# A change to a kernel

A Trainium2 kernel in Tile for eight cores. Each change is traced through the code before it is run; then its result is given, and at the end why.

## The inputs

From the reference program:

~~~python
D_MODEL = 1024
BATCH = 1
SEQ = 128
DEPTH = 4
DEC_BATCH = 1
DEC_SEQ = 512
PAST_LEN = 128
GRID_W = 64
N_MIXERS = 3
N_HEADS = 16
N_KV_HEADS = 4
HEAD_DIM = D_MODEL // N_HEADS
Q_PER_KV = N_HEADS // N_KV_HEADS
QKV_DIM = (N_HEADS + 2 * N_KV_HEADS) * HEAD_DIM
WINDOW = 128
BLOCK = 128
ROPE_THETA = 10000.0
POOL_WINDOWS = (2, 4, 8, 16)
N_POOL_GROUPS = 4
POOL_GROUP_DIM = D_MODEL // N_POOL_GROUPS
N_FFT_GROUPS = 4
FFT_GROUP_DIM = D_MODEL // N_FFT_GROUPS
D_FF = ((8 * D_MODEL // 3 + 127) // 128) * 128
CONV_W = 3
EPS = 1e-6
NEG_INF = -1e30
N_ATTN_LAYERS = (DEPTH + 2) // 3
N_POOL_LAYERS = (DEPTH + 1) // 3
N_FFT_LAYERS = DEPTH // 3
kernel_name = 'hybrid_diffusion_prefix_trunk_step'
_drawn_inputs = setup_float32
def setup_float32(seed: int = 0) -> dict:
    key = jax.random.key(0)
    ks = jax.random.split(key, 24)
    def nrm(k, shape, scale=1.0):
        return jax.random.normal(k, shape, jnp.float32) * scale
    cache_shape = (DEC_BATCH, N_ATTN_LAYERS, PAST_LEN, N_KV_HEADS, HEAD_DIM)
    return {
        'x_prompt': nrm(ks[0], (BATCH, SEQ, D_MODEL)),
        'x_sample': nrm(ks[1], (DEC_BATCH, DEC_SEQ, D_MODEL)),
        'cache_k': nrm(ks[2], cache_shape),
        'cache_v': nrm(ks[3], cache_shape),
        'c': nrm(ks[4], (DEC_BATCH, D_MODEL)),
        'c_ctx': nrm(ks[5], (D_MODEL,)),
        'norm_mix': 1.0 + nrm(ks[6], (DEPTH, D_MODEL), 0.1),
        'norm_ffn': 1.0 + nrm(ks[7], (DEPTH, D_MODEL), 0.1),
        'ada_w': nrm(ks[8], (DEPTH, D_MODEL, 6 * D_MODEL), 0.5 * D_MODEL ** -0.5),
        'ada_b': nrm(ks[9], (DEPTH, 6 * D_MODEL), 0.02),
        'attn_w_qkv': nrm(ks[10], (N_ATTN_LAYERS, D_MODEL, QKV_DIM), D_MODEL ** -0.5),
        'attn_q_norm': 1.0 + nrm(ks[11], (N_ATTN_LAYERS, HEAD_DIM), 0.1),
        'attn_k_norm': 1.0 + nrm(ks[12], (N_ATTN_LAYERS, HEAD_DIM), 0.1),
        'attn_sink': nrm(ks[13], (N_ATTN_LAYERS, N_HEADS)),
        'attn_w_o': nrm(ks[14], (N_ATTN_LAYERS, N_HEADS * HEAD_DIM, D_MODEL), (N_HEADS * HEAD_DIM) ** -0.5),
        'pool_w': nrm(ks[15], (N_POOL_LAYERS, N_POOL_GROUPS, POOL_GROUP_DIM, POOL_GROUP_DIM), POOL_GROUP_DIM ** -0.5),
        'pool_scale': 1.0 + nrm(ks[16], (N_POOL_LAYERS, D_MODEL), 0.1),
        'fnet_w': nrm(ks[17], (N_FFT_LAYERS, D_MODEL, D_MODEL), D_MODEL ** -0.5),
        'ffn_w_in': nrm(ks[18], (DEPTH, D_MODEL, 2 * D_FF), D_MODEL ** -0.5),
        'ffn_conv_w': nrm(ks[19], (DEPTH, CONV_W, 2 * D_FF), CONV_W ** -0.5),
        'ffn_conv_b': nrm(ks[20], (DEPTH, 2 * D_FF), 0.02),
        'ffn_w_out': nrm(ks[21], (DEPTH, D_FF, D_MODEL), D_FF ** -0.5),
    }
def setup_float32(seed=0):
    import zlib
    import numpy as np
    out = dict(_drawn_inputs(seed))
    spreads = {}
    factors = {'cache_k': 3.174, 'attn_q_norm': 8.0, 'attn_sink': 8.0, 'ffn_conv_b': 5.079}
    for name, (base, spread) in spreads.items():
        noise = np.random.default_rng([zlib.crc32(name.encode()), seed]).standard_normal(out[name].shape)
        drawn = base * np.exp(spread * noise) if base else spread * noise
        out[name] = __import__('jax').numpy.asarray(drawn.astype(out[name].dtype))
    for name, factor in factors.items():
        out[name] = (out[name] * factor).astype(out[name].dtype)
    return out
def setup_inputs():
    return {k: jnp.asarray(v).astype(jnp.bfloat16) for k, v in setup_float32(0).items()}
~~~

## The kernel

This version passes the check below. Parts that the changes do not touch are left out, as marked.

~~~python
import math
import numpy as np
import ml_dtypes
from concourse import mybir, bass
M8 = ("core_a", "core_b", "hbm")
ALU = mybir.AluOpType
ACT = mybir.ActivationFunctionType
AX = mybir.AxisListType
BF = mybir.dt.bfloat16
F32 = mybir.dt.float32
I32 = mybir.dt.int32
EPS = 1e-6
P = 128
CH = [(256, 0), (256, 0), (128, 1)]
KIND = [0, 1, 2, 0]
def input_shard_spec():
    return {
        "x_prompt": (None, None, M8),
        "x_sample": (None, None, M8),
        "norm_mix": (None, M8),
        "norm_ffn": (None, M8),
        "ada_w": (None, None, M8),
# ... lines 23 to 29 left out
def _bf(a):
    return np.ascontiguousarray(np.asarray(a, np.float32).astype(ml_dtypes.bfloat16))
def _tables():
# ... lines 33 to 45 left out
    rope = np.tile(np.stack([cos, sin], 0).reshape(2, 4, 128, 1, 64), (1, 1, 1, 3, 1))
# ... lines 47 to 67 left out
    def dft(L, s):
        a = 2 * np.pi * ((np.arange(L)[:, None] * np.arange(L)[None, :]) % L) / L
        return np.cos(a) * s, np.sin(a) * s
# ... lines 71 to 80 left out
def kernel(tc, ins, outs):
    nc = tc.nc
    V, S, G, T, SP = nc.vector, nc.scalar, nc.gpsimd, nc.tensor, nc.sync
    groups = [list(range(8))]
    tabs = {k: nc.inline_tensor(v, name="tab_" + k) for k, v in _tables().items()}
# ... lines 86 to 89 left out
    with st:
# ... lines 91 to 96 left out
        def ps(shape, dt, tag, bufs):
            return pp.tile(shape, dt, name="ps_" + tag, tag=tag, bufs=bufs)
        def after(inst, mark):
            if mark is not None:
                tc.add_manual_dep(inst.ins, mark.ins.name, mybir.DependencyInfo(mybir.DependencyClass.Sync, mybir.DependencyReason.DATA), reason="pace loads")
        def load(out, in_, mark=None):
            after(SP.dma_start(out=out, in_=in_), mark)
        ident = cp.tile([P, P], BF, name="ident")
        rows = cp.tile([64, P], BF, name="rows")
        scr = cp.tile([P, 8], F32, name="scr")
        V.memset(scr[:, bass.ds(pidv, 1)], 0.0)
        S.dma_start(out=rows[0:8, :], in_=ins["c"].rearrange("b (k p) -> (b k) p", p=P))
        S.dma_start(out=rows[8:16, :], in_=ins["c_ctx"].rearrange("(k p) -> k p", p=P))
        S.dma_start(out=ident[:], in_=tabs["ident"][:, :])
        S.dma_start(out=rows[16:40, :], in_=ins["ada_b"].rearrange("l (t p) -> (l t) p", p=P))
        S.dma_start(out=rows[40:44, :], in_=ins["norm_mix"][:, :])
        S.dma_start(out=rows[44:48, :], in_=ins["norm_ffn"][:, :])
        G.dma_start(out=rows[48:49, :], in_=ins["pool_scale"][:, :])
        adaw = {}
        def load_ada(l, mark=None):
            t = wp.tile([P, 8, 768], BF, name="adaw", tag="adaw", bufs=1)
            src = ins["ada_w"][l].rearrange("(k p) c -> p k c", p=P)
            w = 4 if l else 2
            for h in range(0, 8, w):
                load(t[:, h:h + w], src[:, h:h + w], mark)
            adaw[l] = t
        load_ada(0)
        xin = cp.tile([P, 5, P], BF, name="xin")
# ... lines 125 to 128 left out
        def load_qkv(j, mark=None):
            t = wq1 if j == 1 else cp.tile([P, 8, 256], BF, name=f"wqkv{j}")
# ... lines 131 to 135 left out
        def load_wo(j, mark=None):
            t = cp.tile([P, 8, P], BF, name=f"wo{j}")
            load(t[:], ins["attn_w_o"][j].rearrange("(k p) c -> p k c", p=P), mark)
            wo[j] = t
        load_qkv(0)
        masks = cp.tile([P, 2, P], BF, name="masks")
        wq1 = cp.tile([P, 8, 256], BF, name="wqkv1")
        rope = wq1[:].rearrange("p k c -> p (k c)")[:, 0:1536].rearrange("p (a f) -> p a f", a=2)
        identf = cp.tile([P, P], F32, name="identf")
        sink = cp.tile([P, 2, 16], BF, name="sink")
        gqk = cp.tile([P, 2, 2, 64], BF, name="gqk")
        ckin = cp.tile([P, 2, 2, 64], BF, name="ckin")
        cv = cp.tile([P, 2, 64], BF, name="cv")
        cw = cp.tile([32, 384], BF, name="cw")
        V.memset(cw[:], 0.0)
        def load_rope(mark):
            load(gqk[:, :, 0, :], ins["attn_q_norm"].rearrange("j d -> (j d)").partition_broadcast(P).rearrange("p (j d) -> p j d", j=2), mark)
            load(gqk[:, :, 1, :], ins["attn_k_norm"].rearrange("j d -> (j d)").partition_broadcast(P).rearrange("p (j d) -> p j d", j=2), mark)
            load(rope, tabs["rope"][:, :, :], mark)
        def load_small(mark):
            load(masks[:], tabs["masks"][:, :, :], mark)
            load(sink[:], ins["attn_sink"].rearrange("j h -> (j h)").partition_broadcast(P).rearrange("p (j h) -> p j h", j=2), mark)
            for j in range(2):
                load(ckin[:, j, 0, :].unsqueeze(1), ins["cache_k"][0, j][:, bass.ds(pid // 2, 1), :], mark)
                load(cv[:, j, :].unsqueeze(1), ins["cache_v"][0, j][:, bass.ds(pid // 2, 1), :], mark)
            load(identf[:], tabs["identf"][:, :], mark)
        def load_conv(mark):
            for h in range(2):
                load(cw[12 * h:12 * h + 12, 0:352], ins["ffn_conv_w"].rearrange("l t c -> (l t) c")[:, bass.ds(pid * 352 + 2816 * h, 352)], mark)
                load(cw[24 + 4 * h:28 + 4 * h, 0:352], ins["ffn_conv_b"][:, bass.ds(pid * 352 + 2816 * h, 352)], mark)
        win, wout = {}, {}
        winb = [cp.tile([P, 8, 2, 384], BF, name=f"win{i}") for i in range(2)]
        for a in winb:
            G.memset(a[:, :, :, 352:384], 0.0)
        def load_ffn(l, mark=None):
            a = winb[l % 2]
            src = ins["ffn_w_in"][l].rearrange("(k p) c -> p k c", p=P)
            for h in range(2):
                load(a[:, :, h, 0:352], src[:, :, bass.ds(pid * 352 + 2816 * h, 352)], mark)
            b = wp.tile([P, 3, 1024], BF, name="wout", tag="wout")
            load(b[:, 0:2, :], ins["ffn_w_out"][l][0:256].rearrange("(k p) c -> p k c", p=P), mark)
            load(b[0:96, 2, :], ins["ffn_w_out"][l][256:352], mark)
            win[l] = a
            wout[l] = b
        pw = cp.tile([P, 2, P], BF, name="pw")
        onehot = cp.tile([P, 8], F32, name="onehot")
        pm = cp.tile([P, 2048 + 128], BF, name="pm")
        Wp = cp.tile([P, 8, P], BF, name="Wp")
        def load_pool(mark):
            load(pw[:], ins["pool_w"][0, 0].rearrange("(k p) c -> p k c", p=P), mark)
            load(onehot[:], tabs["onehot"][bass.ds(pid * 128, 128), :], mark)
            load(pm[:], tabs["pm"][bass.ds(pid * 128, 128), :], mark)
        def prep_pool():
            for k in range(8):
                V.tensor_scalar(out=Wp[:, k, :], in0=pw[:, k % 2, :], scalar1=onehot[:, k:k + 1], scalar2=None, op0=ALU.mult)
        fw = cp.tile([P, 8, P], BF, name="fw")
        dftD = cp.tile([P, 2, 2, 256], BF, name="dftD")
        dftL = cp.tile([P, 4096 + 256], BF, name="dftL")
        def load_fft(mark):
            load(fw[:], ins["fnet_w"][0].rearrange("(k p) c -> p k c", p=P), mark)
            load(dftD[:].rearrange("p a b c -> p (a b c)"), tabs["dftD"][:, :], mark)
            load(dftL[:, 0:2048], tabs["dftL"][:, 0:2048], mark)
            load(dftL[:, 2048:], tabs["dftL"][:, 2048:], mark)
        ones = cp.tile([P, 1], BF, name="ones")
        V.memset(ones[:], 1.0 / 1024)
        onesb = cp.tile([P, P], BF, name="onesb")
        V.memset(onesb[:], 1.0)
        NT = [n // P for n, _ in CH]
        WID = [n + 2 * (n // P) for n, _ in CH]
        Hb = [[cp.tile([P, 8, WID[c] // 2], F32, name=f"H{g}_{c}") for c in range(3)] for g in range(2)]
        Ob = [cp.tile([P, 8, CH[c][0]], BF, name=f"O{c}") for c in range(3)]
        Zb = [cp.tile([P, 8, CH[c][0]], BF, name=f"Z{c}") for c in range(3)]
        Mb = cp.tile([P, 4, 8, 12], F32, name="Mb")
        KV = [cp.tile([P, 8, 128], BF, name="KV")] * 2
# ... lines 210 to 213 left out
        def bcast(dst, src, **kw):
            s = cc.sems[sem_i[0]]
            sem_i[0] += 1
            inc = cc.remote_dma_broadcast_einops(dst, src, remote_sem=s, **kw)
            cc.wait_inc(s, inc, acquire=[dst])
            return cc.last_trigger
        pt = ps([P, 64], BF, "tp", 1)
        T.transpose(pt[:, 0:49], rows[0:49, :], ident[0:49, 0:49])
        cols = cp.tile([P, 64], F32, name="cols")
        V.tensor_copy(cols[:, 0:49], pt[:, 0:49])
        csil = cp.tile([P, 8, 2], BF, name="csil")
        S.activation(out=csil[:].rearrange("p k c -> p c k"), in_=cols[:, 0:16].rearrange("p (c k) -> p c k", c=2), func=ACT.Silu)
        adab = cols[:, 16:40].rearrange("p (l t) -> p l t", l=4)
        own = {}
        trig = {}
        def ada(l):
            ms = sp.tile([P, 6, 2], F32, name="ms", tag="ms")
            for h in range(2):
                pa = ps([P, 6, 2], F32, "mm", 3)
                for t in range(6):
                    for k in range(4):
                        T.matmul(pa[:, t, :], lhsT=adaw[l][:, 4 * h + k, t * P:(t + 1) * P], rhs=csil[:, 4 * h + k, :], start=(k == 0), stop=(k == 3))
                V.tensor_tensor(out=ms[:], in0=pa[:], in1=(ms[:] if h else adab[:, l, :].unsqueeze(2).broadcast_to([P, 6, 2])), op=ALU.add)
            trig[l] = bcast(Mb[:, l], ms[:].rearrange("p t c -> p (t c)"), repeat="R p f -> S p R f")
            yield
        def ada_own(l):
            mv = Mb[:, l].rearrange("p r (t c) -> p (r t) c", c=2).rearrange("p (m j) c -> p m j c", m=6)
            o = cp.tile([P, 6, 2], F32, name=f"own{l}")
            V.tensor_copy(o[:].unsqueeze(2), mv[:, :, bass.ds(pidv, 1), :])
            gs = cp.tile([P, 2, 2], F32, name=f"gs{l}")
            for w in range(2):
                V.scalar_tensor_tensor(out=gs[:, w, :], in0=o[:, 3 * w + 1, :], scalar=1.0, in1=cols[:, 40 + 4 * w + l:41 + 4 * w + l].broadcast_to([P, 2]), op0=ALU.add, op1=ALU.mult)
            sh = cp.tile([P, 2, 8, 2], BF, name=f"sh{l}")
            own[l] = (o, gs, sh)
        def ada_shift(l):
            mv = Mb[:, l].rearrange("p r (t c) -> p (r t) c", c=2).rearrange("p (m j) c -> p m j c", m=6)
            V.tensor_copy(own[l][2][:], mv[:, 0::3, :, :])
        for _ in ada(0):
            pass
        xc = [cp.tile([P, n], F32, name=f"x{c}") for c, (n, _) in enumerate(CH)]
        load_rope(trig[0])
        sq0 = []
        pq0 = ps([P, 8], F32, "sc", 4)
        for c in range(3):
            for i in range(NT[c]):
                t = 2 * c + i
                pt = ps([P, P], BF, "mm", 3)
                T.transpose(pt[:], xin[:, t, :], ident[:])
                (V.tensor_copy if i == 0 else S.copy)(xc[c][:, i * P:(i + 1) * P], pt[:])
            sq = kp.tile([P, CH[c][0]], BF, name=f"sq{c}", tag=f"sq{c}")
            S.activation(out=sq[:], in_=xc[c][:], func=ACT.Square)
            sq0.append(sq)
        for c in range(3):
            for i in range(NT[c]):
                T.matmul(pq0[:, 2 * c + i:2 * c + i + 1], lhsT=sq0[c][:, i * P:(i + 1) * P], rhs=ones[:], start=True, stop=True)
        gq8 = cp.tile([P, 2, 192], BF, name="gq8")
        cg = cp.tile([P, 2, 4, 192], BF, name="cg")
        sg_ = cp.tile([P, 2, 4, 192], BF, name="sg_")
        def prep_rope(j):
            g3 = gq8[:, j, :].rearrange("p (h d) -> p h d", h=3)
            V.tensor_copy(g3[:, 0:2, :], gqk[:, j, 0, :].unsqueeze(1).broadcast_to([P, 2, 64]))
            V.tensor_scalar(out=g3[:, 2, :], in0=gqk[:, j, 1, :], scalar1=8.0, scalar2=None, op0=ALU.mult)
            g4 = gq8[:, j, :].rearrange("p (g s e) -> p g s e", s=2, e=16)
            gw = sp.tile([P, 192], BF, name="gw", tag="gw")
            w4 = gw[:].rearrange("p (g s e) -> p g s e", s=2, e=16)
            for s_ in range(2):
                V.tensor_copy(w4[:, :, s_, :], g4[:, :, 1 - s_, :])
            V.tensor_tensor(out=cg[:, j], in0=rope[:, 0].rearrange("p (t f) -> p t f", t=4), in1=gq8[:, j, :].unsqueeze(1).broadcast_to([P, 4, 192]), op=ALU.mult)
            V.tensor_tensor(out=sg_[:, j], in0=rope[:, 1].rearrange("p (t f) -> p t f", t=4), in1=gw[:].unsqueeze(1).broadcast_to([P, 4, 192]), op=ALU.mult)
        sinks = cp.tile([P, 2, 2], F32, name="sinks")
        nsink = cp.tile([P, 2, 2], F32, name="nsink")
        ckT = cp.tile([P, 2, P], BF, name="ckT")
        def prep_attn():
            V.tensor_copy(sinks[:].unsqueeze(2), sink[:].rearrange("p j (k t) -> p j k t", t=2)[:, :, bass.ds(pidv, 1), :])
            V.tensor_scalar(out=nsink[:], in0=sinks[:], scalar1=-1.0, scalar2=None, op0=ALU.mult)
            for j in range(2):
                G.tensor_copy(ckin[:, j, 1, :], ckin[:, j, 0, :])
                pt = ps([P, P], BF, "tp", 1)
                T.transpose(pt[:], ckin[:, j].rearrange("p a d -> p (a d)"), ident[:])
                V.tensor_copy(ckT[:, j, :], pt[:])
        convc = cp.tile([P, 3, 32], F32, name="convc")
        convs = cp.tile([P, 3, 8], F32, name="convs")
        def prep_conv():
            for t in range(3):
                pt = ps([P, 32], BF, "tp", 1)
                T.transpose(pt[:], cw[:, t * P:(t + 1) * P], ident[0:32, 0:32])
                V.tensor_copy(convc[:, t, :], pt[:])
            V.tensor_reduce(out=convs[:], in_=convc[:, :, 0:24].rearrange("p t (g k) -> p t g k", k=3), axis=AX.X, op=ALU.add)
        ffc = {}
        def prep_ffn(l):
            sh = own[l][2]
            pw_ = ps([P, 6, 2], F32, "tp", 1)
            for mt in range(3):
                for h in range(2):
                    for k in range(8):
                        T.matmul(pw_[:, 2 * mt + h, :], lhsT=win[l][:, k, h, mt * P:(mt + 1) * P], rhs=sh[:, 1, k, :], start=(k == 0), stop=(k == 7))
            pad = kp.tile([P, 6, 2], BF, name="pad", tag="pad")
            V.tensor_scalar(out=pad[:], in0=pw_[:], scalar1=-1.0, scalar2=None, op0=ALU.mult)
            cb = kp.tile([P, 6, 2], F32, name="cb", tag="cb")
            cvv = convs[:].rearrange("p t (h l) -> p t h l", h=2)[:, :, :, l].unsqueeze(3).broadcast_to([P, 3, 2, 2])
            cbb = convc[:, :, 24:32].rearrange("p t (h l) -> p t h l", h=2)[:, :, :, l].unsqueeze(3).broadcast_to([P, 3, 2, 2])
            c4 = cb[:].rearrange("p (t h) c -> p t h c", h=2)
            V.tensor_tensor(out=c4, in0=pw_[:].rearrange("p (t h) c -> p t h c", h=2), in1=cvv, op=ALU.mult)
            V.tensor_tensor(out=c4, in0=c4, in1=cbb, op=ALU.add)
            ffc[l] = (pad, cb, dgs[l])
        dgs = {}
        def prep_dg(l, mt):
            if mt == 0:
                dgs[l] = kp.tile([P, 6, 3, P], BF, name="dg", tag="dg", bufs=1)
            for h in range(2):
                for i in range(3):
                    q = 12 * h + 3 * l + i
                    V.tensor_scalar(out=dgs[l][:, 2 * mt + h, i, :], in0=ident[:], scalar1=convc[:, mt, q:q + 1], scalar2=None, op0=ALU.mult)
        bias = {}
        def prep_bias(l, j, conds=(0, 1)):
            sh = own[l][2]
            for cd in conds:
                pb = ps([P, 256], F32, "sc", 4)
                for k in range(8):
                    T.matmul(pb[:], lhsT=sh[:, 0, k, cd:cd + 1].broadcast_to([P, P]), rhs=wqkv[j][:, k, :], start=(k == 0), stop=(k == 7))
                b = kp.tile([P, 256], F32, name="qb", tag=f"rb{cd}", bufs=1)
                V.tensor_copy(b[:], pb[:])
                bias[j, cd] = b
                yield
        Wcs = cp.tile([P, 8, 256], BF, name="Wcs")
        def prep_fft():
            fv = fw[:].rearrange("p (g j) c -> p g j c", j=2)
            wv = Wcs[:].rearrange("p (g t) c -> p g t c", t=2)
            for ct in range(2):
                for s_ in range(2):
                    pf = ps([P, 4, P], F32, "sc", 4)
                    for jt in range(2):
                        T.matmul(pf[:], lhsT=dftD[:, jt, s_, ct * P:(ct + 1) * P], rhs=fv[:, :, jt, :], start=(jt == 0), stop=(jt == 1))
                    V.tensor_copy(wv[:, :, ct, s_ * P:(s_ + 1) * P], pf[:])
                    yield
        fsv = cp.tile([P, 2], F32, name="fsv")
        def prep_fsv(l):
            pv = ps([P, 2], F32, "tp", 1)
            for k in range(8):
                T.matmul(pv[:], lhsT=Wcs[:, k, 0:P], rhs=own[l][2][:, 0, k, :], start=(k == 0), stop=(k == 7))
            yield
            for cd, L in ((0, 512), (1, 128)):
                V.tensor_scalar(out=fsv[:, cd:cd + 1], in0=pv[:, cd:cd + 1], scalar1=math.sqrt(L / 256), scalar2=None, op0=ALU.mult)
        bg = []
        def fill(n):
            while n > 0 and bg:
                try:
                    next(bg[0])
                    n -= 1
                except StopIteration:
                    bg.pop(0)
        def drain():
            while bg:
                fill(1)
        mhalf = cp.tile([P, 8], F32, name="mhalf")
        V.memset(mhalf[:], -0.5)
        def rsqrt(out, v, w):
            G.tensor_tensor(out=out, in0=v, in1=mhalf[:, 0:w], op=ALU.pow)
# ... lines 372 to 374 left out
        def send_a(l, w, c):
            n, cd = CH[c]
            hf = kp.tile([P, WID[c] // 2], F32, name=f"hs{c}", tag=f"hs{c}")
            sq = kp.tile([P, n], BF, name=f"sq{c}", tag=f"sq{c}")
            S.activation(out=sq[:], in_=xc[c][:], func=ACT.Square)
            V.tensor_scalar(out=hf[:].bitcast(BF)[:, 0:n], in0=xc[c][:], scalar1=own[l][1][:, w, cd:cd + 1], scalar2=None, op0=ALU.mult)
            pend[c] = (hf, sq)
        def send_b(c):
            n, cd = CH[c]
            hf, sq = pend[c]
            g = gen[c]
            gen[c] ^= 1
            pq = ps([P, 2], F32, "tp", 1)
            for i in range(NT[c]):
                T.matmul(pq[:, i:i + 1], lhsT=sq[:, i * P:(i + 1) * P], rhs=ones[:], start=True, stop=True)
            V.tensor_scalar(out=hf[:, n // 2:], in0=pq[:, 0:NT[c]], scalar1=EPS / 8, scalar2=None, op0=ALU.add)
            cur[c] = Hb[g][c]
            return bcast(Hb[g][c][:], hf[:], repeat="R p f -> S p R f")
        def recv(c):
            n = CH[c][0]
            Hf = cur[c]
            v = sp.tile([P, NT[c]], F32, name="ssv", tag=f"ssv{c}")
            V.tensor_reduce(out=v[:], in_=Hf[:, :, n // 2:].rearrange("p r t -> p t r"), axis=AX.X, op=ALU.add)
            r = sp.tile([P, NT[c]], F32, name="rr", tag=f"rr{c}")
            rsqrt(r[:], v[:], NT[c])
            return Hf[:].bitcast(BF), r
        def add_x(c, psum, gain):
            V.scalar_tensor_tensor(out=xc[c][:], in0=psum, scalar=gain, in1=xc[c][:], op0=ALU.mult, op1=ALU.add)
        qkT, vt, ys = {}, {}, {}
        def qkv_mm(j, c, H):
            pq = ps([P, NT[c], 256], F32, "mm", 3)
            for i in range(NT[c]):
                for k in range(8):
                    T.matmul(pq[:, i, :], lhsT=H[:, k, i * P:(i + 1) * P], rhs=wqkv[j][:, k, :], start=(k == 0), stop=(k == 7))
            return pq
        class Post:
            def __init__(self, j, c, pqs, r):
                self.j, self.c, self.pqs, self.r = j, c, pqs, r
                self.nt = NT[c]
            def rotate(self):
                j, c, nt = self.j, self.c, self.nt
                cd = CH[c][1]
                self.qf = qf = kp.tile([P, nt, 256], BF, name="qf", tag=f"qf{nt}", bufs=2)
                for i in range(nt):
                    V.scalar_tensor_tensor(out=qf[:, i, :], in0=self.pqs[:, i, :], scalar=self.r[:, i:i + 1], in1=bias[j, cd][:], op0=ALU.mult, op1=ALU.add)
                self.sq = kp.tile([P, nt, 192], F32, name="qsq", tag=("zs0" if c == 0 else "zs1" if c == 1 else "zs2"), bufs=1)
                S.activation(out=self.sq[:], in_=qf[:, :, 0:192], func=ACT.Square)
                self.t1 = t1 = kp.tile([P, nt, 192], BF, name="rt1", tag="rt1", bufs=2)
                if cd == 1:
                    V.tensor_tensor(out=t1[:, 0, :], in0=qf[:, 0, 0:192], in1=gq8[:, j, :], op=ALU.mult)
                else:
                    t2 = kp.tile([P, nt, 192], BF, name="rt2", tag="rt2", bufs=2)
                    V.tensor_tensor(out=t1[:], in0=qf[:, :, 0:192], in1=cg[:, j, 2 * c:2 * c + nt, :], op=ALU.mult)
                    for i in range(nt):
                        for s_ in range(2):
                            q4 = qf[:, i, 0:192].rearrange("p (g s e) -> p g s e", s=2, e=16)
                            o4 = t2[:, i].rearrange("p (g s e) -> p g s e", s=2, e=16)
                            sn = sg_[:, j, 2 * c + i, :].rearrange("p (g s e) -> p g s e", s=2, e=16)
                            V.tensor_tensor(out=o4[:, :, s_, :], in0=q4[:, :, 1 - s_, :], in1=sn[:, :, s_, :], op=ALU.mult)
                    V.tensor_tensor(out=t1[:], in0=t1[:], in1=t2[:], op=ALU.add)
            def norms(self):
                nt = self.nt
                v = sp.tile([P, nt * 3], F32, name="qv", tag=f"qv{nt}")
                V.tensor_reduce(out=v[:].rearrange("p (t h) -> p t h", t=nt), in_=self.sq[:].rearrange("p t (h d) -> p t h d", h=3), axis=AX.X, op=ALU.add)
                V.tensor_scalar(out=v[:], in0=v[:], scalar1=64 * EPS, scalar2=None, op0=ALU.add)
                self.ri = kp.tile([P, nt, 3], F32, name="qr", tag=f"qr{self.c}")
                rsqrt(self.ri[:].rearrange("p t h -> p (t h)"), v[:], nt * 3)
                self.qk = kp.tile([P, nt, 256], BF, name="qk", tag=f"qk{nt}", bufs=2)
                S.copy(self.qk[:, :, 0:128], self.t1[:, :, 0:128])
            def scale(self):
                c, nt, qk, ri, qf = self.c, self.nt, self.qk, self.ri, self.qf
                for i in range(nt):
                    V.tensor_scalar(out=qk[:, i, 128:256].rearrange("p (a d) -> p a d", a=2), in0=self.t1[:, i, 128:192].unsqueeze(1).broadcast_to([P, 2, 64]), scalar1=ri[:, i, 2:3], scalar2=None, op0=ALU.mult)
                yn = kp.tile([P, nt, 2], F32, name="yn", tag=f"yn{c}")
                V.tensor_scalar(out=yn[:], in0=ri[:, :, 0:2], scalar1=-1.0, scalar2=None, op0=ALU.mult)
                if c == 2:
                    self.kvs = kp.tile([P, 128], BF, name="kvs", tag="kvs")
                    G.tensor_copy(self.kvs[:, 0:64], qk[:, 0, 128:192])
                    G.tensor_copy(self.kvs[:, 64:128], qf[:, 0, 192:256])
                for i in range(nt):
                    vt[2 * c + i] = qf[:, i, 192:256]
                    ys[2 * c + i] = (ri[:, i, 0:2], yn[:, i, :])
        def qkv_tr(c, qk):
            for i in range(NT[c]):
                pt = ps([P, 256], BF, "mm", 3)
                T.transpose(pt[:, 0:128], qk[:, i, 0:128], ident[:])
                T.transpose(pt[:, 128:256], qk[:, i, 128:256], ident[:])
                t = kp.tile([P, 256], BF, name="qkT", tag=f"qkT{2 * c + i}", bufs=1)
                (V.tensor_copy if i == 0 else S.copy)(t[:], pt[:])
                qkT[2 * c + i] = t
# ... lines 465 to 475 left out
        def at_mm(j, t):
            keys = at_keys(j, t)
            nk = len(keys)
            scs = []
            for h in range(2):
                hs = slice(64 * h, 64 * h + 64)
                sc = ps([P, nk * P], F32, "sc", 4)
                for a, (kt, _, mk) in enumerate(keys):
                    T.matmul(sc[:, a * P:(a + 1) * P], lhsT=qkT[t][hs, 0:128], rhs=kt[hs, :], start=True, stop=(mk is None))
                    if mk is not None:
                        T.matmul(sc[:, a * P:(a + 1) * P], lhsT=ident[:], rhs=masks[:, mk, :], start=False, stop=True)
                scs.append(sc)
            att[t] = dict(keys=keys, scs=scs)
        def at_max(j, t):
            d = att[t]
            nk = len(d["keys"])
            mx = sp.tile([P, 2], F32, name="mx", tag="mx")
            nm = sp.tile([P, 2], F32, name="nm", tag="nm", bufs=3)
            d["es"] = es = sp.tile([P, 2], F32, name="es", tag="es", bufs=3)
            d["den"] = den = sp.tile([P, 2], F32, name="den", tag="den", bufs=3)
            d["prs"] = []
            for h in range(2):
                V.tensor_reduce(out=mx[:, h:h + 1], in_=d["scs"][h][:], axis=AX.X, op=ALU.max)
                V.scalar_tensor_tensor(out=nm[:, h:h + 1], in0=mx[:, h:h + 1], scalar=ys[t][1][:, h:h + 1], in1=nsink[:, j, h:h + 1], op0=ALU.mult, op1=ALU.min)
                pr = kp.tile([P, 512], BF, name="pr", tag="pr", bufs=4)
                S.activation(out=pr[:, 0:nk * P], in_=d["scs"][h][:], func=ACT.Exp, bias=nm[:, h:h + 1], scale=ys[t][0][:, h:h + 1], accum_out=den[:, h:h + 1])
                d["prs"].append(pr)
            V.tensor_tensor(out=es[:], in0=sinks[:, j, :], in1=nm[:], op=ALU.add)
        def at_exp(t):
            S.activation(out=att[t]["es"][:], in_=att[t]["es"][:], func=ACT.Exp)
        def at_pt(t):
            d = att[t]
            nk = len(d["keys"])
            d["pT"] = []
            for h in range(2):
                pt = ps([P, 512], BF, "mm", 3)
                for a in range(nk):
                    T.transpose(pt[:, a * P:(a + 1) * P], d["prs"][h][:, a * P:(a + 1) * P], ident[:])
                pT = kp.tile([P, 512], BF, name="pT", tag="pT", bufs=3)
                (V.tensor_copy if h == 0 else S.copy)(pT[:, 0:nk * P], pt[:, 0:nk * P])
                d["pT"].append(pT)
        def at_pv(t):
            d = att[t]
            nk = len(d["keys"])
            den, es = d["den"], d["es"]
            po = ps([P, P], F32, "mm", 3)
            for h in range(2):
                for a, (_, vv, _m) in enumerate(d["keys"]):
                    T.matmul(po[:, 64 * h:64 * h + 64], lhsT=d["pT"][h][:, a * P:(a + 1) * P], rhs=vv, start=(a == 0), stop=(a == nk - 1))
            V.tensor_tensor(out=den[:], in0=den[:], in1=es[:], op=ALU.add)
            V.reciprocal(den[:], den[:])
            on = kp.tile([P, P], BF, name="on", tag="on")
            V.tensor_tensor(out=on[:].rearrange("p (h d) -> p h d", h=2), in0=po[:].rearrange("p (h d) -> p h d", h=2), in1=den[:].unsqueeze(2).broadcast_to([P, 2, 64]), op=ALU.mult)
            d["on"] = on
        def at_out(t):
            c, i = (t // 2, t % 2)
            if i == 0:
                os_t[c] = kp.tile([P, CH[c][0]], BF, name="os", tag=f"os{c}")
            pt = ps([P, P], BF, "tp", 1)
            T.transpose(pt[:], att[t]["on"][:], ident[:])
            V.tensor_copy(os_t[c][:, i * P:(i + 1) * P], pt[:])
            if i == NT[c] - 1:
                bcast(Ob[c][:], os_t[c][:], repeat="R p f -> S p R f")
        def wo_mm(j, c):
            pm_ = ps([P, CH[c][0]], F32, "mm", 3)
            for k in range(8):
                T.matmul(pm_[:], lhsT=wo[j][:, k, :], rhs=Ob[c][:, k, :], start=(k == 0), stop=(k == 7))
            return pm_
        def attn_s(l, j, hook=None):
            g = own[l][0][:, 2, 0:1]
            H0, r0 = recv(0)
            H1, r1 = recv(1)
            a = Post(j, 0, qkv_mm(j, 0, H0), r0)
            b = Post(j, 1, qkv_mm(j, 1, H1), r1)
            if hook:
                hook()
            a.rotate()
            a.norms()
            b.rotate()
            a.scale()
            b.norms()
            qkv_tr(0, a.qk)
            at_mm(j, 0)
            b.scale()
            at_max(j, 0)
            at_exp(0)
            if j == 1:
                fill(2)
            qkv_tr(1, b.qk)
            at_mm(j, 1)
            at_max(j, 1)
            at_exp(1)
            at_pt(0)
            at_mm(j, 2)
            at_max(j, 2)
            at_exp(2)
            at_pt(1)
            at_pv(0)
            at_mm(j, 3)
            at_max(j, 3)
            at_exp(3)
            at_pt(2)
            at_pv(1)
            at_out(0)
            at_out(1)
            at_pv(2)
            at_pt(3)
            at_out(2)
            at_pv(3)
            at_out(3)
            if j == 0:
                prep_conv()
                prep_dg(0, 0)
            pa = wo_mm(j, 0)
            add_x(0, pa[:], g)
            send_a(l, 1, 0)
            fill(1)
            send_b(0)
            if j == 0:
                prep_dg(0, 1)
            pb = wo_mm(j, 1)
            add_x(1, pb[:], g)
            send_a(l, 1, 1)
            send_b(1)
        def attn_p(j):
            H, r = recv(2)
            p = Post(j, 2, qkv_mm(j, 2, H), r)
            yield
            p.rotate()
            p.norms()
            yield
            p.scale()
            yield
            qkv_tr(2, p.qk)
            yield
            at_mm(j, 4)
            at_max(j, 4)
            at_exp(4)
            yield
            yield
            at_pt(4)
            yield
            at_pv(4)
            yield
            bcast(KV[j][:], p.kvs[:], repeat="R p f -> S p R f")
            yield
            at_out(4)
            yield
            yield
            yield
        def out_p(l, j):
            pm_ = wo_mm(j, 2)
            add_x(2, pm_[:], own[l][0][:, 2, 1:2])
            send_a(l, 1, 2)
            for i_out, off in ((2, 0), (3, 64)):
                SP.dma_start(out=outs[i_out][0, j], in_=KV[j][:].rearrange("p (g b) f -> p g b f", b=2)[:, :, 0, off:off + 64])
            yield
            send_b(2)
            yield
        def tok_mm(H, i, W, w, r, t, eng):
            py = ps([P, w], F32, *MS[t % 2])
            for k in range(8):
                T.matmul(py[:], lhsT=H[:, k, i * P:(i + 1) * P], rhs=W[:, k, :], start=(k == 0), stop=(k == 7))
            y = kp.tile([P, 256], BF, name="y", tag=f"y{t}", bufs=1)
# ... lines 640 to 644 left out
        MS = (("mm", 3), ("sc", 4))
        gp = cp.tile([P, 2], F32, name="gp")
# ... lines 647 to 666 left out
        def fft_shift(l, c):
            cd = CH[c][1]
            if c != 1:
                V.scalar_tensor_tensor(out=xc[c][:, 0:1], in0=fsv[:, cd:cd + 1], scalar=own[l][0][:, 2, cd:cd + 1], in1=xc[c][:, 0:1], op0=ALU.mult, op1=ALU.add)
        MIX = {1: (pool_mm, Wp, 128), 2: (fft_mm, Wcs, 256)}
        def mix_s(l):
            mm, W, w = MIX[l]
            if l == 1:
                V.tensor_scalar(out=gp[:], in0=own[l][0][:, 2, :], scalar1=cols[:, 48:49], scalar2=None, op0=ALU.mult)
            else:
                fft_shift(l, 0)
            gain = gp[:, 0:1] if l == 1 else own[l][0][:, 2, 0:1]
            hr = [recv(0), recv(1)]
            ys = {t: tok_mm(hr[t // 2][0], t % 2, W, w, hr[t // 2][1], t, t % 2) for t in range(4)}
            fill(1)
            for c in range(2):
                po = mm(c, ys)
                add_x(c, po[:], gain)
                send_a(l, 1, c)
            fill(1)
            send_b(0)
            send_b(1)
        def mix_p(l):
            mm, W, w = MIX[l]
            if l == 2:
                fft_shift(l, 2)
            gain = gp[:, 1:2] if l == 1 else own[l][0][:, 2, 1:2]
            H, r = recv(2)
            ys = {4: tok_mm(H, 0, W, w, r, 4, 0)}
            yield
            po = mm(2, ys)
            add_x(2, po[:], gain)
            send_a(l, 1, 2)
            yield
            sent[0] = send_b(2)
            yield
        sent = [None]
        us = [cp.tile([P, 6, 514], BF, name="us0"), cp.tile([P, 6, 130], BF, name="us1")]
        acts = [cp.tile([P, 3, CH[c][0]], BF, name=f"act{c}") for c in range(3)]
        def edges(l, cd):
            V.tensor_copy(us[cd][:, :, 0::us[cd].shape[2] - 1], ffc[l][0][:, :, cd:cd + 1].broadcast_to([P, 6, 2]))
        def scale_diag(c):
            H, r = recv(c)
            rh = sp.tile([P, NT[c]], BF, name="rh", tag=f"rh{c}")
            V.tensor_copy(rh[:], r[:])
            rl = sp.tile([P, NT[c]], F32, name="rl", tag=f"rl{c}")
            V.tensor_tensor(out=rl[:], in0=r[:], in1=rh[:], op=ALU.subtract)
            D = kp.tile([P, 2, NT[c], P], BF, name="rD", tag=f"zs{c}", bufs=1)
# ... lines 715 to 718 left out
        class Up:
            def __init__(self, l, c):
                self.l, self.c = l, c
                self.n, self.cd = CH[c]
                self.base = 1 + (256 if c == 1 else 0)
                self.rb = kp.tile([P, self.n], F32, name="rb", tag=f"rb{c}", bufs=1)
                self.late = []
            def diag(self):
                self.D = scale_diag(self.c)[1]
            def evac(self, m, pu):
                V.tensor_tensor(out=us[self.cd][:, m, self.base:self.base + self.n], in0=pu[:], in1=self.rb[:], op=ALU.mult)
            def step(self, m):
                H = cur[self.c][:].bitcast(BF)
                pu = ps([P, self.n], F32, *MS[m % 2])
                for k in range(8):
                    i = T.matmul(pu[:], lhsT=win[self.l][:, k, m % 2, (m // 2) * P:(m // 2 + 1) * P], rhs=H[:, k, 0:self.n], start=(k == 0), stop=(k == 7))
                if m < 1:
                    self.late.append((m, pu))
                elif m == 1:
                    pr = ps([P, self.n], F32, "mm", 3)
                    for e in range(2):
                        T.matmul(pr[:], lhsT=onesb[:], rhs=self.D[:, e].rearrange("p t q -> p (t q)"), start=(e == 0), stop=(e == 1))
                    S.copy(self.rb[:], pr[:])
                    self.late.append((m, pu))
                    for a in self.late:
                        self.evac(*a)
                else:
                    self.evac(m, pu)
                return i
        def conv(l, c, mt):
            n, cd = CH[c]
            base = 1 + (256 if c == 1 else 0)
            pad, cb, dg = ffc[l]
            pc = ps([P, 2, n], F32, "sc", 4)
            for h in range(2):
                m = 2 * mt + h
                for i in range(3):
                    T.matmul(pc[:, h, :], lhsT=dg[:, m, i, :], rhs=us[cd][:, m, base - 1 + i:base - 1 + i + n], start=(i == 0), stop=(i == 2))
            sg = kp.tile([P, 256], BF, name="sg", tag="sg", bufs=2)
            S.activation(out=sg[:, 0:n], in_=pc[:, 0, :], func=ACT.Silu, bias=cb[:, 2 * mt, cd:cd + 1])
            V.scalar_tensor_tensor(out=acts[c][:, mt, :], in0=pc[:, 1, :], scalar=cb[:, 2 * mt + 1, cd:cd + 1], in1=sg[:, 0:n], op0=ALU.add, op1=ALU.mult)
        zs_t = {}
        def down(l, c, mo):
            n, cd = CH[c]
            if mo == 0:
                zs_t[c] = kp.tile([P, 8, n], BF, name="zs", tag=f"zs{c}", bufs=1)
            pd = ps([P, n], F32, *MS[mo % 2])
            for kk in range(3):
                kpn = P if kk < 2 else 96
                T.matmul(pd[:], lhsT=wout[l][0:kpn, kk, mo * P:(mo + 1) * P], rhs=acts[c][0:kpn, kk, :], start=(kk == 0), stop=(kk == 2))
            (S.copy if mo % 2 else V.tensor_copy)(zs_t[c][:, mo, :], pd[:])
            if mo == 7:
                bcast(Zb[c][:], zs_t[c][:], rearrange="R p S f -> S p R f")
        def zsum(l, c):
            n, cd = CH[c]
            pz = ps([P, n], F32, "mm", 3)
            for k in range(8):
                T.matmul(pz[:], lhsT=ident[:], rhs=Zb[c][:, k, :], start=(k == 0), stop=(k == 7))
            add_x(c, pz[:], own[l][0][:, 5, cd:cd + 1])
        def ffn_s(l, up_bg, tail_bg, hook=None, mid=None):
            u0, u1 = Up(l, 0), Up(l, 1)
            u0.diag()
            for m in range(6):
                i = u0.step(m)
                if m == 0 and hook:
                    hook(i)
                if m == 2:
                    u1.diag()
                    bg.extend(up_bg)
                if m > 1:
                    fill(1)
            for m in range(6):
                u1.step(m)
                if m == 2:
                    edges(l, 0)
                fill(1)
                if m == 3:
                    conv(l, 0, 0)
                elif m == 5:
                    conv(l, 0, 1)
            conv(l, 0, 2)
            fill(1)
            conv(l, 1, 0)
            fill(1)
            conv(l, 1, 1)
            fill(1)
            for mo in range(4):
                down(l, 0, mo)
            fill(1)
            conv(l, 1, 2)
            fill(1)
            for mo in range(4, 8):
                down(l, 0, mo)
            drain()
            if mid:
                mid()
            for mo in range(8):
                down(l, 1, mo)
            bg.extend(tail_bg)
            zsum(l, 0)
            if l == 3:
                fill(2)
                store(0)
                fill(4)
                zsum(l, 1)
                fill(2)
                store(1)
                drain()
                return
            send_a(l + 1, 0, 0)
            fill(2)
            send_b(0)
            fill(4)
            zsum(l, 1)
            send_a(l + 1, 0, 1)
            fill(2)
            send_b(1)
            drain()
        def ffn_p(l):
            edges(l, 1)
            u = Up(l, 2)
            u.diag()
            for m in range(6):
                u.step(m)
                yield
            for mt in range(3):
                conv(l, 2, mt)
                yield
            for mo in range(0, 8, 2):
                down(l, 2, mo)
                down(l, 2, mo + 1)
                yield
        def z_p(l):
            zsum(l, 2)
            send_a(l + 1, 0, 2)
            yield
            send_b(2)
            yield
        def store(c):
            cd = CH[c][1]
            for i in range(NT[c]):
                t = 2 * c + i
                pt = ps([P, P], F32, "mm", 3)
                T.transpose(pt[:], xc[c][:, i * P:(i + 1) * P], identf[:])
                ft = kp.tile([P, P], BF, name="ft", tag="ft")
                (V.tensor_copy if i == 0 else S.copy)(ft[:], pt[:])
                F = Ob[c][:].rearrange("p a b -> p (a b)")[:, i * 1024:(i + 1) * 1024]
                bcast(F.rearrange("p (r f) -> p r f", r=8), ft[:], repeat="R p f -> S p R f")
                dst = outs[1][0, t * P:(t + 1) * P, :] if cd == 0 else outs[0][0]
                SP.dma_start(out=dst, in_=F)
        def nop(n):
            for i in range(n):
                yield
        ada_own(0)
        for c, (n, cd) in enumerate(CH):
            hf = kp.tile([P, WID[c] // 2], F32, name=f"hs{c}", tag=f"hs{c}")
# ... lines 875 to 879 left out
            if c == 0:
                first = mk
        ada_shift(0)
        for _ in prep_bias(0, 0, (0,)):
            pass
        load_small(first)
        prep_rope(0)
        load_wo(0, mk)
        load_conv(mk)
        load_ffn(0, mk)
        load_ada(1, mk)
        load_pool(mk)
        load_fft(mk)
        def mid_qkv():
            for _ in prep_bias(0, 0, (1,)):
                pass
            prep_attn()
        ap = attn_p(0)
        bg.append(ap)
        attn_s(0, 0, mid_qkv)
        bg.clear()
        prep_dg(0, 2)
        prep_ffn(0)
        def prep0():
            prep_pool()
            yield
            prep_rope(1)
            yield
        def hk0(m):
            load_ffn(1, m)
        def ld0():
            load_ada(2, sent[0])
            yield
        def out_p0():
            yield from out_p(0, 0)
            sent[0] = None
        ffn_s(0, [ap, ada(1), prep0(), out_p(0, 0)], [ffn_p(0)], hk0, lambda: ((ada_own(1), ada_shift(1)), load_ada(2, mk)))
        mix_s(1)
        for mt in range(3):
            prep_dg(1, mt)
        prep_ffn(1)
        def hk1(m):
            load_ffn(2, m)
        def late1():
            load_ada(3, sent[0])
            yield
        ffn_s(1, [z_p(0), ada(2), nop(3), mix_p(1), late1()], [ffn_p(1), prep_fft(), prep_fsv(2)], hk1, lambda: (ada_own(2), ada_shift(2)))
        mix_s(2)
        for mt in range(3):
            prep_dg(2, mt)
        prep_ffn(2)
        def hk2(m):
            load_ffn(3, m)
        def late2():
            load_qkv(1, sent[0])
            load_wo(1, sent[0])
            yield
        ffn_s(2, [z_p(1), ada(3), nop(3), mix_p(2), late2()], [ffn_p(2), prep_bias(3, 1)], hk2, lambda: (ada_own(3), ada_shift(3)))
        bg.append(z_p(2))
        attn_s(3, 1)
        drain()
        for mt in range(3):
            prep_dg(3, mt)
        prep_ffn(3)
        def last():
            yield from ffn_p(3)
            zsum(3, 2)
            yield
            store(2)
            yield
        ffn_s(3, [attn_p(1), out_p(3, 1)], [last()])
~~~

## The check

Each version is built for the chip and then run in the instruction-level simulator with its race detector on. The run must end, and the outputs must be finite and agree with the reference within bounds. A version can fail by a data race, a semaphore race, a deadlock, NaN or inf, wrong values, a read of memory that it has not written, or a refusal by the build. The simulator fills memory that was never written with NaN and refuses most reads of bytes that still belong to an earlier tile. Tile gives a tile its slot at its first write; tiles of one tag take their slots in the order in which the code first writes them, while other ready work may be reordered; a deadlock over slots is found when the kernel is built.

## Change 1, to the kernel above

~~~diff
--- before.py
+++ after.py
@@ -149,9 +149,9 @@
         cw = cp.tile([32, 384], BF, name="cw")
         V.memset(cw[:], 0.0)
         def load_rope(mark):
+            load(rope, tabs["rope"][:, :, :], mark)
             load(gqk[:, :, 0, :], ins["attn_q_norm"].rearrange("j d -> (j d)").partition_broadcast(P).rearrange("p (j d) -> p j d", j=2), mark)
             load(gqk[:, :, 1, :], ins["attn_k_norm"].rearrange("j d -> (j d)").partition_broadcast(P).rearrange("p (j d) -> p j d", j=2), mark)
-            load(rope, tabs["rope"][:, :, :], mark)
         def load_small(mark):
             load(masks[:], tabs["masks"][:, :, :], mark)
             load(sink[:], ins["attn_sink"].rearrange("j h -> (j h)").partition_broadcast(P).rearrange("p (j h) -> p j h", j=2), mark)
@@ -233,7 +233,7 @@
                 for t in range(6):
                     for k in range(4):
                         T.matmul(pa[:, t, :], lhsT=adaw[l][:, 4 * h + k, t * P:(t + 1) * P], rhs=csil[:, 4 * h + k, :], start=(k == 0), stop=(k == 3))
-                V.tensor_tensor(out=ms[:], in0=pa[:], in1=(ms[:] if h else adab[:, l, :].unsqueeze(2).broadcast_to([P, 6, 2])), op=ALU.add)
+                trig["ms", l] = V.tensor_tensor(out=ms[:], in0=pa[:], in1=(ms[:] if h else adab[:, l, :].unsqueeze(2).broadcast_to([P, 6, 2])), op=ALU.add)
             trig[l] = bcast(Mb[:, l], ms[:].rearrange("p t c -> p (t c)"), repeat="R p f -> S p R f")
             yield
         def ada_own(l):
@@ -251,7 +251,7 @@
         for _ in ada(0):
             pass
         xc = [cp.tile([P, n], F32, name=f"x{c}") for c, (n, _) in enumerate(CH)]
-        load_rope(trig[0])
+        load_rope(trig["ms", 0])
         sq0 = []
         pq0 = ps([P, 8], F32, "sc", 4)
         for c in range(3):
@@ -294,10 +294,10 @@
         convc = cp.tile([P, 3, 32], F32, name="convc")
         convs = cp.tile([P, 3, 8], F32, name="convs")
         def prep_conv():
+            pt = ps([P, 3, 32], BF, "tp", 1)
             for t in range(3):
-                pt = ps([P, 32], BF, "tp", 1)
-                T.transpose(pt[:], cw[:, t * P:(t + 1) * P], ident[0:32, 0:32])
-                V.tensor_copy(convc[:, t, :], pt[:])
+                T.transpose(pt[:, t, :], cw[:, t * P:(t + 1) * P], ident[0:32, 0:32])
+            V.tensor_copy(convc[:], pt[:])
             V.tensor_reduce(out=convs[:], in_=convc[:, :, 0:24].rearrange("p t (g k) -> p t g k", k=3), axis=AX.X, op=ALU.add)
         ffc = {}
         def prep_ffn(l):
@@ -315,7 +315,7 @@
             c4 = cb[:].rearrange("p (t h) c -> p t h c", h=2)
             V.tensor_tensor(out=c4, in0=pw_[:].rearrange("p (t h) c -> p t h c", h=2), in1=cvv, op=ALU.mult)
             V.tensor_tensor(out=c4, in0=c4, in1=cbb, op=ALU.add)
-            ffc[l] = (pad, cb, dgs[l])
+            ffc[l] = (pad, cb)
         dgs = {}
         def prep_dg(l, mt):
             if mt == 0:
@@ -541,64 +541,81 @@
             for k in range(8):
                 T.matmul(pm_[:], lhsT=wo[j][:, k, :], rhs=Ob[c][:, k, :], start=(k == 0), stop=(k == 7))
             return pm_
-        def attn_s(l, j, hook=None):
+        def attn_s(l, j):
             g = own[l][0][:, 2, 0:1]
             H0, r0 = recv(0)
             H1, r1 = recv(1)
+            if j == 0:
+                prep_rope(0)
             a = Post(j, 0, qkv_mm(j, 0, H0), r0)
             b = Post(j, 1, qkv_mm(j, 1, H1), r1)
-            if hook:
-                hook()
+            fill(1)
             a.rotate()
             a.norms()
             b.rotate()
+            S.activation(out=scr[:, 1:2], in_=mhalf[:, 0:1], func=ACT.Exp)
+            if j == 0:
+                prep_attn()
             a.scale()
             b.norms()
             qkv_tr(0, a.qk)
             at_mm(j, 0)
+            fill(1)
             b.scale()
             at_max(j, 0)
             at_exp(0)
-            if j == 1:
-                fill(2)
             qkv_tr(1, b.qk)
+            if j == 0:
+                fill(1)
             at_mm(j, 1)
             at_max(j, 1)
             at_exp(1)
             at_pt(0)
             at_mm(j, 2)
+            fill(1)
             at_max(j, 2)
             at_exp(2)
             at_pt(1)
             at_pv(0)
+            if j == 1:
+                fill(1)
             at_mm(j, 3)
             at_max(j, 3)
             at_exp(3)
             at_pt(2)
             at_pv(1)
             at_out(0)
+            if j == 1:
+                fill(1)
             at_out(1)
             at_pv(2)
             at_pt(3)
+            if j == 1:
+                fill(1)
             at_out(2)
             at_pv(3)
-            at_out(3)
             if j == 0:
                 prep_conv()
-                prep_dg(0, 0)
+            at_out(3)
+            fill(1)
             pa = wo_mm(j, 0)
             add_x(0, pa[:], g)
             send_a(l, 1, 0)
+            prep_dg(l, 0)
             fill(1)
             send_b(0)
-            if j == 0:
-                prep_dg(0, 1)
             pb = wo_mm(j, 1)
+            fill(1)
             add_x(1, pb[:], g)
             send_a(l, 1, 1)
+            prep_dg(l, 1)
+            drain()
             send_b(1)
         def attn_p(j):
             H, r = recv(2)
+            if j == 0:
+                for _ in prep_bias(0, 0, (1,)):
+                    pass
             p = Post(j, 2, qkv_mm(j, 2, H), r)
             yield
             p.rotate()
@@ -612,16 +629,12 @@
             at_max(j, 4)
             at_exp(4)
             yield
-            yield
             at_pt(4)
             yield
             at_pv(4)
             yield
+            at_out(4)
             bcast(KV[j][:], p.kvs[:], repeat="R p f -> S p R f")
-            yield
-            at_out(4)
-            yield
-            yield
             yield
         def out_p(l, j):
             pm_ = wo_mm(j, 2)
@@ -748,7 +761,8 @@
         def conv(l, c, mt):
             n, cd = CH[c]
             base = 1 + (256 if c == 1 else 0)
-            pad, cb, dg = ffc[l]
+            pad, cb = ffc[l]
+            dg = dgs[l]
             pc = ps([P, 2, n], F32, "sc", 4)
             for h in range(2):
                 m = 2 * mt + h
@@ -777,7 +791,10 @@
             add_x(c, pz[:], own[l][0][:, 5, cd:cd + 1])
         def ffn_s(l, up_bg, tail_bg, hook=None, mid=None):
             u0, u1 = Up(l, 0), Up(l, 1)
+            if l in (1, 2):
+                prep_dg(l, 0)
             u0.diag()
+            prep_ffn(l)
             for m in range(6):
                 i = u0.step(m)
                 if m == 0 and hook:
@@ -785,6 +802,10 @@
                 if m == 2:
                     u1.diag()
                     bg.extend(up_bg)
+                    if l in (1, 2):
+                        prep_dg(l, 1)
+                if m == 3:
+                    prep_dg(l, 2)
                 if m > 1:
                     fill(1)
             for m in range(6):
@@ -890,16 +911,8 @@
         load_ada(1, mk)
         load_pool(mk)
         load_fft(mk)
-        def mid_qkv():
-            for _ in prep_bias(0, 0, (1,)):
-                pass
-            prep_attn()
-        ap = attn_p(0)
-        bg.append(ap)
-        attn_s(0, 0, mid_qkv)
-        bg.clear()
-        prep_dg(0, 2)
-        prep_ffn(0)
+        bg.append(attn_p(0))
+        attn_s(0, 0)
         def prep0():
             prep_pool()
             yield
@@ -913,11 +926,8 @@
         def out_p0():
             yield from out_p(0, 0)
             sent[0] = None
-        ffn_s(0, [ap, ada(1), prep0(), out_p(0, 0)], [ffn_p(0)], hk0, lambda: ((ada_own(1), ada_shift(1)), load_ada(2, mk)))
+        ffn_s(0, [out_p(0, 0), ada(1), prep0()], [ffn_p(0)], hk0, lambda: ((ada_own(1), ada_shift(1)), load_ada(2, mk)))
         mix_s(1)
-        for mt in range(3):
-            prep_dg(1, mt)
-        prep_ffn(1)
         def hk1(m):
             load_ffn(2, m)
         def late1():
@@ -925,9 +935,6 @@
             yield
         ffn_s(1, [z_p(0), ada(2), nop(3), mix_p(1), late1()], [ffn_p(1), prep_fft(), prep_fsv(2)], hk1, lambda: (ada_own(2), ada_shift(2)))
         mix_s(2)
-        for mt in range(3):
-            prep_dg(2, mt)
-        prep_ffn(2)
         def hk2(m):
             load_ffn(3, m)
         def late2():
@@ -935,16 +942,12 @@
             load_wo(1, sent[0])
             yield
         ffn_s(2, [z_p(1), ada(3), nop(3), mix_p(2), late2()], [ffn_p(2), prep_bias(3, 1)], hk2, lambda: (ada_own(3), ada_shift(3)))
-        bg.append(z_p(2))
+        bg.extend([z_p(2), attn_p(1)])
         attn_s(3, 1)
-        drain()
-        for mt in range(3):
-            prep_dg(3, mt)
-        prep_ffn(3)
         def last():
             yield from ffn_p(3)
             zsum(3, 2)
             yield
             store(2)
             yield
-        ffn_s(3, [attn_p(1), out_p(3, 1)], [last()])
+        ffn_s(3, [out_p(3, 1)], [last()])
~~~

### Trace

1. Hunks in order.
- `load_rope`: the rope load moves first.
- `ada`: the DVE add is kept as `trig["ms", l]`, and `load_rope` now hangs on it.
- `prep_conv`: one `tp` tile [128,3,32] BF and one copy replace three tiles.
- `ffc[l]` drops the dg tile; `conv` takes `dgs[l]`.
- `attn_s`: no hook; it adds `prep_rope(0)`, `prep_attn`, an Exp into `scr[:, 1:2]`, new `fill`s, `prep_dg(l, 0)` and `prep_dg(l, 1)`, and a `drain()`.
- `attn_p`: does `prep_bias(0, 0, (1,))` itself, drops yields, and puts `at_out(4)` before the KV broadcast.
- `ffn_s`: takes over `prep_ffn` and the remaining `prep_dg`.
- Main: the background lists change.

2. Rope loading. Is `trig["ms", 0]` set before use? `for _ in ada(0)` runs to the end, and the key is last set at h=1. `after` reads `mark.ins`, the form already used on the matmul returned by `u0.step`. The rope view lies in `wq1`; its next overwrite is `load_qkv(1, ...)` in `late2` of layer 2, while `prep_rope(1)` runs in layer 0. No reader of rope comes after the overwrite.

3. `prep_rope(0)` is still called in main after `load_small(first)`, and again in `attn_s`. Does the repeat change values? It rewrites `gq8`, `cg` and `sg_` from the unchanged `gqk` and `rope`; no step updates in place. It is redundant work with the same result.

4. `prep_conv`. Three transposes write columns 0–31, 32–63 and 64–95 of one bank, 192 bytes in all. The Trainium skill's PSUM page says a 2-byte transpose writes pairs as words and clears only bits, not data. Each run starts at byte 0, 64 or 128 and has 32 elements, so every pair is an aligned word and earlier columns keep their data. The copy [128,3,32] into `convc[:]` matches in shape. `at_out(3)` takes the single `tp` slot after the copy has read it.

5. Is `scr[:, 1:2]` legal? `scr` is [128,8] F32; `mhalf` is memset to -0.5 before any call. The only other write is the early DVE memset at `bass.ds(pidv, 1)`. Tile tracks the write-after-write on one tile, and nothing printed reads `scr`. Exp(-0.5) is finite.

6. Background trips, j=0. `bg` is `[attn_p(0)]`. The fills give: after Post b, the bias and qkv; after `at_mm(j, 0)`, rotate and norms; after `qkv_tr(1)`, scale; after `at_mm(j, 2)`, `qkv_tr(2)`; after `at_out(3)`, `at_mm(j, 4)`, max and exp; after `send_a(l, 1, 0)`, `at_pt(4)`; after `wo_mm(j, 1)`, `at_pv(4)`; `drain()` gives `at_out(4)` and KV. `bias[0, 1]` exists before `p.rotate()`. `prep_attn` fills `sinks`, `nsink` and `ckT` before `at_mm(j, 0)`.

7. Background trips, j=1: `[z_p(2), attn_p(1)]`. Fill 1: `zsum(2, 2)` and `send_a(3, 0, 2)`. Fill 2: `send_b(2)`. Fill 3 finishes `z_p` without using up the count and runs attn_p's `recv(2)` and qkv. Does `recv(2)` see the layer 3 buffer? `cur[2]` was set in fill 2, so yes. Fill 4, after `at_pv(0)`, rotates; then scale, `qkv_tr`, scores, `at_pt`, `at_pv`, and the drain. `bias[1, 1]` comes from `prep_bias(3, 1)` at layer 2's tail.

8. PSUM slots: mm 3, sc 4, tp 1, eight banks. j=0: three qkv tiles hold all mm slots. Do their releases depend on another mm tile? The rotates need `r` and `bias`, not mm. `prep_bias` uses sc. `qkv_tr(0)` takes two mm tiles after a and b have rotated, and `qkv_tr(1)` follows `p.rotate`. No cycle.

9. j=1, tightest place: `pq` of chunk 2 is held from fill 3 until fill 4, across `at_pt(1)` and `at_pv(0)`. Two mm slots remain: pt h0 and pt h1. pT has `bufs=3`: two tiles for t=0 and one for t=1 h0, so the copy of t=1 h1 waits for `at_pv(0)` h=0 to release a pT. `po` needs an mm slot. Could that close a cycle? pt h0's copy goes into the third pT slot and frees its mm slot; `po` takes it, its h=0 matmuls free a pT, and h1 then copies. This rests on slots coming from a free pool, which is how Tile allocates; a strict ring would instead make `po` or a pt wait for `pq`. The old order also held `pq` while `wo_mm(j, 1)`, `pu` of m=0 and `pr` took mm slots, four tiles with `pq` still unread, so a ring would have blocked there. No cycle found.

10. SBUF tags. `rt1` with bufs 2: a, b, p; in j=0 p takes a's slot after `a.scale()`. `zs2`: p.sq follows layer 2's zs broadcast, and precedes the layer 3 `D`. `rb1`: `bias[0, 1]` is read in `p.rotate`, before `Up(0, 1).rb`; in layer 3 `bias[1, 1]` likewise. nm, es and den with bufs 3: at most three live before `at_pv(0)`; `at_max(j, 3)` follows it, `at_max(j, 4)` follows `at_pv(3)`. pr with bufs 4: four live at most.

11. dg has bufs 1. `prep_dg(3, 0)` in `attn_s` opens a new tile; are the old readers done? `conv(2, ...)`, including `ffn_p(2)`, was drained in `ffn_s(2)`. Layers 1 and 2 write parts 0, 1, 2 at the start, m=2 and m=3; layers 0 and 3 write 0 and 1 in `attn_s` and 2 at m=3. The first `conv(l, 0, 0)` is at u1's m=3, `conv(l, 0, 2)` after the loop. In layer 0 `convc` is filled by `prep_conv` before `prep_dg(0, 0)`. All parts come first.

12. `prep_ffn(l)` now follows `u0.diag()`. It reads `win[l]`, `own[l][2]`, `convc` and `convs`, all ready; it writes `ffc[l]` before `edges(l, 0)`, and `pad`/`cb` after the former layer drained. Its `tp` tile is read only by DVE. `scale_diag` is partly left out.

13. Broadcasts: each attention layer still sends five Ob pieces' worth in three `at_out` calls, one KV, and H pieces once, so the semaphore count is unchanged and the order is equal on all cores. KV is one tile for both j; `out_p(0, 0)` reads it in `ffn_s(0)` and the j=1 broadcast comes in `attn_s(3, 1)`. Is a peer's write held until that read is finished? The printed `bcast` shows only `acquire=[dst]`. Three layers of exchanges lie between, so nothing printed points to a fault.

14. `out_p(0, 0)` now leads `up_bg`: Ob[2] and KV were broadcast in `attn_s`. `ada(1)` finishes by `drain()` before `mid` runs `ada_own(1)`. `H` of chunk 2 is sent before `ffn_p(0)`.

15. Weighing. No fault was found. The riskiest place is the held `pq` in layer 3 with pT at three slots; it is closed by `at_pv(0)` being able to take pt h0's freed slot, then by the rotate at the next fill. What remains is cross-core reuse of KV and the unseen helpers. The forecast is that the version passes.

Verdict before the run: it passes the check (chance of passing: 86 in 100).

### Result

The version passed the check.

## Why change 1 passed

A near version read memory that it had not written, or went out of bounds:

~~~text
concourse.bass_interp.WorkerFailure: Worker process crashed during simulation: 1 (exit code 1), 3 (exit code 1), 4 (exit code 1), 5 (exit code 1), 6 (exit code 1), 7 (exit code 1), 8 (exit code 1)
Worker 1 raised RuntimeError: Attempt to read data for sbuf tensor scr_117 (id: 8) accessed memory that's uninitialized
(The other workers' errors are in this exception's `raised`, and on stderr.)
~~~

From that version to this one:

~~~diff
--- before.py
+++ after.py
@@ -554,5 +554,5 @@
             a.norms()
             b.rotate()
-            S.activation(out=scr[:, 1:2], in_=scr[:, 1:2], func=ACT.Exp)
+            S.activation(out=scr[:, 1:2], in_=mhalf[:, 0:1], func=ACT.Exp)
             if j == 0:
                 prep_attn()
~~~

The easiest place to break is the added Exp: its result in `scr[:, 1:2]` has no printed reader, but its input must still be written memory. `scr` has eight columns, and its only printed earlier write is `V.memset(scr[:, bass.ds(pidv, 1)], 0.0)`: one column, picked by the core's id.

The near version read `scr[:, 1:2]`. That column is written only where `pidv` is 1. The message names `scr_117`, and the crashed workers are 1 and 3 to 8. The missing worker 2 is likely the core with `pidv` 1, if workers count from 1.

This version reads `mhalf[:, 0:1]`. `V.memset(mhalf[:], -0.5)` fills all eight columns on every core and stands before `attn_s` is called, so the read is defined and Tile orders ACT after the memset. The output is a plain write. The deciding rule comes from the check and the message: an Exp that reads float32 memory never written is refused, whatever becomes of the result.

The rest also holds: `prep_attn` runs before `at_mm(j, 0)`, each `prep_dg` part precedes the `conv` that reads it, and after `at_pv(0)` the held chunk-2 `pq` is read by the rotate that the next `fill(1)` runs. The pass settles nothing about the chip.

The trace in hindsight. The forecast was right. Step 5 decided it: it found the writer of `mhalf` and that `scr` has only the one-column memset, though it did not spell out that reading `scr` would fail on the other cores.

Step 13 is loosely worded where it says "in three `at_out` calls": `at_out` is called five times per attention layer (t = 0 to 4) and broadcasts in three of them, at t = 1, 3 and 4.

Step 12 rested on the partly left-out `scale_diag`. Step 13 left KV reuse across cores open; the simulator reported no race there. Step 9 rested on slots coming from a free pool; the build accepted that schedule.

To carry over. When an added warm-up instruction has a throwaway result, still check that its input slice was written on every core; a memset at a core-dependent column covers only that one column per core.
